# A change to a kernel

A Trainium2 kernel in raw Bass. Each change is traced through the code before it is run; then its result is given, and at the end why.

## The inputs

From the reference program:

~~~python
D_MODEL = 1024
BATCH = 1
SEQ = 1024
DEPTH = 1
DEC_BATCH = 1
DEC_SEQ = 64
PAST_LEN = 512
CHUNK = 64
Q_BLOCK = 128
N_MEM = 256
EPS = 1e-6
BRANCH_W = D_MODEL // 2
N_BRANCH = 3
SB_HEADS = 8
SB_DIM = BRANCH_W // SB_HEADS
SB_W = SB_HEADS * SB_DIM
GLA_HEADS = 4
GLA_DK = 64
GLA_DV = BRANCH_W // GLA_HEADS
GLA_K = GLA_HEADS * GLA_DK
GLA_V = GLA_HEADS * GLA_DV
GLA_RANK = 16
GLA_TAU = 16.0
MEM_HEADS = 4
MEM_DIM = BRANCH_W // MEM_HEADS
MEM_W = MEM_HEADS * MEM_DIM
SPLITS = (SB_W, SB_W, SB_W, GLA_K, GLA_K, GLA_V, GLA_RANK, GLA_V, MEM_W, N_BRANCH * D_MODEL)
IN_W = SB_W * 3 + GLA_K * 2 + GLA_V * 2 + GLA_RANK + MEM_W + N_BRANCH * D_MODEL
N_GROUPS = 4
EXPERTS_PER_GROUP = 8
N_EXPERTS = N_GROUPS * EXPERTS_PER_GROUP
TOP_K = 2
D_EXPERT = D_MODEL // 2
MOE_BLOCK = 128
kernel_name = 'hybrid_stream_sb_gla_hmoe_step'
~~~

The reference program's inputs, by name, type and shape:

~~~text
x_prompt: float32 [1, 1024, 1024]
x_sample: float32 [1, 64, 1024]
mem_prompt: float32 [1, 256, 1024]
cache_sb_k: float32 [1, 1, 512, 8, 64]
cache_sb_v: float32 [1, 1, 512, 8, 64]
state_gla: float32 [1, 1, 4, 64, 128]
cache_mem_k: float32 [1, 1, 256, 4, 128]
cache_mem_v: float32 [1, 1, 256, 4, 128]
norm_mix: float32 [1, 1024]
w_in: float32 [1, 1024, 6672]
w_gla_a2: float32 [1, 16, 256]
b_gla_a: float32 [1, 256]
gla_norm: float32 [1, 512]
norm_mem: float32 [1, 1024]
w_mem_kv: float32 [1, 1024, 1024]
w_branch: float32 [1, 3, 512, 1024]
w_out: float32 [1, 1024, 1024]
norm_ffn: float32 [1, 1024]
w_coarse: float32 [1, 1024, 4]
b_coarse: float32 [1, 4]
w_fine: float32 [1, 4, 1024, 8]
b_fine: float32 [1, 4, 8]
w_e_gate: float32 [1, 32, 1024, 512]
w_e_up: float32 [1, 32, 1024, 512]
w_e_down: float32 [1, 32, 512, 1024]
norm_final: float32 [1024]
~~~

## The kernel

This version passes the check below. Parts that the changes do not touch are left out, as marked.

~~~python
from contextlib import ExitStack
import concourse.bass as bass
from concourse import mybir
F32 = mybir.dt.float32
F32R = mybir.dt.float32r
BF16 = mybir.dt.bfloat16
I32 = mybir.dt.int32
U32 = mybir.dt.uint32
ACT = mybir.ActivationFunctionType
ALU = mybir.AluOpType
AX = mybir.AxisListType
P = 128
D = 1024
KC = D // P
SEQ, DEC = 1024, 64
T = SEQ + DEC
NT = 9
FULL = SEQ // P
GROUPS = [(0, 384), (384, 384), (768, 320)]
WIDE = [(0, 512), (512, 512), (1024, 64)]
PAST, NMEM, CH = 512, 256, 64
EPS = 1e-6
SBH, SBD = 8, 64
BW = 512
# ... lines 25 to 27 left out
RANK, TAU = 16, 16.0
# ... lines 29 to 33 left out
def rows_of(t):
    return P if t < FULL else DEC
# ... lines 36 to 47 left out
    for i, (wh, wl, xh, xl) in enumerate(parts):
        nc.tensor.matmul(out, wl, xh, start=(opens and i == 0), stop=False)
        nc.tensor.matmul(out, wh, xl, start=False, stop=False)
        last = nc.tensor.matmul(out, wh, xh, start=False, stop=(closes and i == len(parts) - 1))
    return last
def build(nc, io, stop_after=99):
# ... lines 54 to 59 left out
    ysd = nc.dram_tensor("expert_rows", (SLOTS, D), F32).ap()
    slot_tok = nc.dram_tensor("slot_token", (SLOTS + 2 * P, 1), I32).ap()
    uid = [0]
    def at(name, shape, dt, off):
        uid[0] += 1
        return nc.alloc_sbuf_tensor_at(f"{name}_{uid[0]}", shape, dt, offset=BASE + off)
    BASE = 16512
    TW = T * 4
    XH, XL = 0, KC * TW
    OS = 2 * KC * TW
    OG, OM = OS + 4 * TW, OS + 8 * TW
    RING = OS + 12 * TW
    CON = RING + 9 * 4096
    R2 = CON + 4096
    END = 212800
    xhi = at("xhi", [P, KC, T], F32R, XH)
    xlo = at("xlo", [P, KC, T], F32R, XL)
# ... lines 77 to 84 left out
    nbias = at("nbias", [P, 64], F32, CON + 2304)
    glrT = at("glrT", [P, T], F32, R2)
    R3 = R2 + TW
    def sems(ctx, prefix, names):
        return [ctx.semaphore(f"{prefix}_{n}") for n in names.split()]
    HW = SBH // 2
    kTh = at("kTh", [P, HW, T], F32R, OG)
    kTl = at("kTl", [P, HW, T], F32R, OG + 4 * TW)
    vn = at("vn", [P, NT, BW], F32, OG + 8 * TW)
    Q0 = OG + 8 * TW + 18432
    qh = [at("qh", [P, T], F32R, Q0 + 2 * TW * i) for i in range(2)]
    ql = [at("ql", [P, T], F32R, Q0 + TW + 2 * TW * i) for i in range(2)]
    qbh = at("qbh", [P, P], F32R, R2 + 49152)
    qbl = at("qbl", [P, P], F32R, CON + 3360)
    assert Q0 + 4 * TW + 1024 <= CON
    whk = at("whk", [P, KC, BW], F32R, Q0)
    kn = at("kn", [P, BW], F32, Q0 + 16384)
    wrk = at("wrk", [P, KC, BW], F32, OS)
    wlk = at("wlk", [P, KC, BW], F32R, OS)
# ... lines 104 to 109 stand in the diff
    ckTl = at("ckTl", [P, 512], F32R, R2 + 6144)
    wrq = at("wrq", [P, KC, P], F32, R2 + 8192)
    wlq = at("wlq", [P, KC, P], F32R, R2 + 8192)
    whq = at("whq", [P, KC, P], F32R, R2 + 12288)
    whv = at("whv", [P, KC, BW], F32R, R2 + 16384)
    wrv = at("wrv", [P, KC, BW], F32, R2 + 32768)
    wlv = at("wlv", [P, KC, BW], F32R, R2 + 32768)
    ATT0, SUF0 = R2 + 16384, R2 + 32768
    attT = [at("attT", [P, 512], F32, SUF0 + 10240 + 2048 * i) for i in range(3)]
    over = at("over", [P, T - DEC], BF16, SUF0 + 8192)
    assert SUF0 + 16384 <= R2 + 49152
    vsh = [at("vsh", [P, 3, BW], F32, Q0 + 2 * TW), at("vsh", [P, 6, BW], F32, OS + TW)]
    cvsh = at("cvsh", [P, 4, P], F32, SUF0 + 6144)
    vcol = at("vcol", [P, HW, NT], F32, CON + 3200)
# ... lines 124 to 130 stand in the diff
    ORDER = ["d", 7, 0, 6, 1, 5, 2, 4, 3]
    QSTEP = [[3, 5, 6]] + [[1, 3, 5]] * (HW - 1)
    CSTEP, SSTEP, LAG = 7, 8, 2
    NP = len(ORDER)
    rounds = [(hp, x) for hp in range(HW) for x in ORDER]
# ... lines 136 to 138 left out
    for t, (hp, x) in enumerate(rounds):
        first = fill[-1][-1] + 1 if fill else 0
        k = PAST + DEC if x == "d" else (x + 1) * P
# ... lines 142 to 155 left out
    for hp in range(HW):
        for i in range(NP):
            if i in QSTEP[hp]:
                events.append(("q", hp + 1, QSTEP[hp].index(i)))
            if i == CSTEP and hp + 1 < HW:
                events.append(("c", hp + 1, 0))
    nth = {e: i for i, e in enumerate(e for e in events if e[:2] != ("q", HW))}
    with ExitStack() as own, Stage(nc) as ctx:
        zz = [own.enter_context(nc.psum_tensor(f"scores{i}", [P, 1024], F32)) for i in range(2)]
        tb = own.enter_context(nc.psum_tensor("turned", [P, 1024], F32))
        mix = own.enter_context(nc.psum_tensor("mixed", [P, 1024], F32))
        half = lambda t, i: t[:, 512 * i:512 * i + 512]
        def extent(t, f):
            x, i = rounds[t][1], fill[t].index(f)
            if x == "d":
                return (DEC, P) if i else (P, 512)
            return P, 256 * min(2, x + 1 - 2 * i)
        OBK, PQ = half(mix, 0), half(mix, 1)
# ... lines 174 to 182 stand in the diff
            ctx, "q", "wq_in ck_in cv_in qwh qwl qprod ckturned pahigh palow glrd qbuilt")
        scored, sdone, scanned, tfilled, tcopied, used, ocopied, overlaid = sems(
            ctx, "sb", "scored sdone scanned tfilled tcopied used ocopied overlaid")
        early_in, late_in, last_in, vcol_in, vdiffed, lastdiffed, cvdiffed, vlast, vzeroed = sems(
# ... lines 187 to 197 left out
        def _(sp):
# ... lines 199 to 202 left out
            def weights(dst, c0, sem):
                for c in range(4):
                    sp.dma_start(dst[:, 2 * c:2 * c + 2, :], w_in_k[:, 2 * c:2 * c + 2, c0:c0 + BW]).then_inc(sem[c], 16)
            def column(x):
                row = vout[x * P + P - 1:x * P + P, :] if x < FULL else vouts[DEC - 1:DEC, :]
                sp.wait_ge(vstored, 16 * x + 16) if x < FULL else sp.wait_ge(vlast, 16)
# ... lines 209 to 215 left out
            def shift(dst, j0, j1, sem):
                sp.dma_start(dst[1:113, :, :], vn[0:112, j0:j1, :]).then_inc(sem, 16)
                sp.dma_start(dst[113:P, :, :], vn[112:P - 1, j0:j1, :]).then_inc(sem, 16)
                i0 = max(j0, 1)
                sp.dma_start(dst[0:1, i0 - j0:, :], vn[P - 1:P, i0 - 1:j1 - 1, :]).then_inc(sem, 16)
# ... lines 221 to 225 left out
            for t in range(NT):
# ... lines 227 to 229 left out
                if t + 2 == NT:
                    sp.wait_ge(normed, NT)
                    sp.dma_start(wrq[:, :, :], w_in_k[:, :, C_SQ:C_SQ + P]).then_inc(wq_in, 16)
# ... lines 233 to 236 left out
                sp.wait_ge(kcopied, t + 1)
                sp.dma_start(kout[t * P:t * P + P, :] if t < FULL else kouts[:, :], kn[0:r, :]).then_inc(kstored, 16)
# ... lines 239 to 241 left out
                sp.wait_ge(vcopied, t + 1)
                sp.dma_start(vout[t * P:t * P + P, :] if t < FULL else vouts[:, :],
                             vn[0:r, t, :]).then_inc(vstored if t < FULL else vlast, 16)
            last = vsh[1][:, 5, :]
            sp.dma_start(last[1:49, :], vn[0:48, FULL, :]).then_inc(last_in, 16)
            sp.dma_start(last[49:DEC, :], vn[48:DEC - 1, FULL, :]).then_inc(last_in, 16)
            sp.dma_start(last[0:1, :], cvf[PAST - 1:PAST, :]).then_inc(last_in, 16)
            cache_load(0)
            def q_load(b):
                c0 = C_SQ + b * P if b < HW else C_LR if b == HW else C_GQ
                sp.wait_ge(qprod, 3 * b)
                sp.dma_start(wrq[:, :, :], w_in_k[:, :, c0:c0 + P]).then_inc(wq_in, 16)
            q_load(1)
            column(FULL)
            for hp in range(HW - 1):
                sp.wait_ge(used, fill[NP * hp][-1] + 1)
                sp.dma_start(cks[:, :, :], ckd[:, :, (hp + 1) * P:(hp + 2) * P]).then_inc(ck_in, 16)
                sp.dma_start(cvs[:, :, :], cvd[:, :, (hp + 1) * P:(hp + 2) * P]).then_inc(cv_in, 16)
                cache_load(hp + 1)
                q_load(hp + 2)
            sp.wait_ge(kstored, 16 * NT)
# ... lines 263 to 269 stand in the diff
            q_load(HW + 1)
        @block.gpsimd
        def _(pool):
            nc.gpsimd.memset(ones[:, :], 1.0)
            nc.gpsimd.memset(ident[:, :], 0.0)
# ... lines 275 to 282 left out
            pool.sem_inc(const, 1)
            def cache_differ(hp):
                pool.wait_ge(cv_in, 64 * hp + 64)
                nc.gpsimd.tensor_tensor(cvs[:, :, :], cvsh[:, :, :], cvs[:, :, :], ALU.subtract).then_inc(cvdiffed, 1)
            pool.wait_ge(masks, 1)
            for q in (qbh, qbl):
                for u in range(2):
                    pool.drain()
# ... lines 291 to 296 stand in the diff
            pool.wait_ge(vprod, NT)
            nc.gpsimd.memset(over[:, 0:T - DEC - P], 0.0)
            nc.gpsimd.memset(cvsh[0:1, 0, :], 0.0)
            pool.drain()
            nc.gpsimd.affine_select(out=over[:, T - DEC - P:T - DEC], in_=ones[:, :], compare_op=ALU.is_ge, fill=0.0,
                                    base=0, pattern=[[1, P]], channel_multiplier=-1)
            pool.drain()
            pool.sem_inc(overlaid, 1)
            pool.wait_ge(vlast, 16)
            pool.wait_ge(last_in, 48)
            nc.gpsimd.tensor_tensor(vn[0:DEC, FULL, :], shifted(FULL)[0:DEC, :], vn[0:DEC, FULL, :],
                                    ALU.subtract).then_inc(lastdiffed, 1)
            for hp in range(HW):
                cache_differ(hp)
        @block.tensor
        def _(pe):
            def turn_x(t):
                r = rows_of(t)
                pe.wait_ge(normed, t + 1)
                for q in range(2):
                    if t:
                        pe.wait_ge(xlow, 2 * t - 1 + q)
                    for k in range(4):
                        kk = 4 * q + k
                        last = nc.tensor.transpose(half(zz[0], q)[:, k * P:k * P + r],
                                                   xn[0:r, kk * P:(kk + 1) * P], ident[0:r, 0:r])
                    last.then_inc(xturned, 1)
            def keep(count):
# ... lines 325 to 337 stand in the diff
                last.then_inc(prod, 1)
            def turn_k(t):
                r = rows_of(t)
                pe.wait_ge(kcopied, t + 1)
                if t:
                    pe.wait_ge(klow, t)
                for hp in range(HW):
                    last = nc.tensor.transpose(OBK[:, hp * P:hp * P + r], kn[0:r, hp * P:(hp + 1) * P], ident[0:r, 0:r])
                last.then_inc(kturned, 1)
            def free_pq(e):
                i = events.index(e)
                if i and events[i - 1] in nth:
                    pe.wait_ge(palow, nth[events[i - 1]] + 1)
                elif i:
                    pe.wait_ge(glrd, events[i - 1][2] + 1)
            def query(b, g):
# ... lines 354 to 359 stand in the diff
                pe.wait_ge(ck_in, 16 * hp + 16)
                if hp:
                    free_pq(("c", hp, 0))
                else:
                    pe.wait_ge(vcopied, FULL)
# ... lines 365 to 396 left out
            def turn(t, f):
                hp, x = rounds[t]
                bank = half(tb, f % 2)
# ... lines 400 to 403 left out
                if x == "d":
                    src = sfx[unit[t][0]]
# ... lines 406 to 416 left out
            def average(t, f):
                hp, x = rounds[t]
                i = fill[t].index(f)
                src = attT[f % 3]
# ... lines 421 to 429 left out
                for j in range(2 * i, min(2 * i + 2, x + 1)) if x != "d" else (range(4) if i == 0 else [4]):
                    for u in range(2):
                        U = slice(64 * u, 64 * u + 64)
                        V = slice(hp * P + 64 * u, hp * P + 64 * u + 64)
# ... lines 434 to 436 left out
                        elif j < 4:
                            last = nc.tensor.matmul(OBK[U, 0:DEC], cvs[:, j, U], src[:, j * P + 64 * u:j * P + 64 * u + 64],
                                                    start=(j == 0), stop=False, skip_group_check=True)
                        else:
                            last = nc.tensor.matmul(OBK[U, 0:DEC], vn[0:DEC, FULL, V], src[0:DEC, U],
# ... lines 442 to 450 left out
            keep(6)
            K = lambda t: natural(t, whk, wlk, kwl, half(zz[1], t % 2), kcopied, kprod)
            V = lambda t: natural(t, whv, wlv, vwl, half(tb, t % 2), vcopied, vprod)
            for t in range(NT):
# ... lines 455 to 464 stand in the diff
            pe.wait_ge(klow, NT)
            pe.wait_ge(vcopied, NT)
            for t in range(NR + LAG):
                hp, i = t // NP, t % NP
# ... lines 469 to 490 left out
        def _(act):
# ... lines 492 to 502 left out
            def x_high(t):
                r = rows_of(t)
                for q in range(2):
                    act.wait_ge(xturned, 2 * t + q + 1)
                    nc.scalar.activation(xhi[:, 4 * q:4 * q + 4, t * P:t * P + r], bycol(half(zz[0], q))[:, :, 0:r],
                                         ACT.Copy).then_inc(xhigh, 1)
            def w_high(dst, src, sem, c, done):
                act.wait_ge(sem[c], 16)
                nc.scalar.activation(dst[:, 2 * c:2 * c + 2, :], src[:, 2 * c:2 * c + 2, :], ACT.Copy).then_inc(done, 1)
            def k_copy(t):
                act.wait_ge(kprod, t + 1)
                if t:
# ... lines 515 to 521 stand in the diff
                nc.scalar.activation(kTh[:, :, t * P:t * P + r], bycol(OBK)[:, :, 0:r], ACT.Copy).then_inc(khigh, 1)
            def q_split(b):
                act.wait_ge(wq_in, 16 * b + 16)
                if b:
                    act.wait_ge(qprod, 3 * b)
                nc.scalar.activation(whq[:, :, :], wrq[:, :, :], ACT.Copy).then_inc(qwh, 1)
            def q_high(b, g):
                c0, n = GROUPS[g]
                act.wait_ge(qprod, 3 * b + place_in_block(b, g) + 1)
                if b < HW:
                    if b == 1:
                        act.wait_ge(vdiffed, FULL)
                    last = nc.scalar.activation(qh[b % 2][:, c0:c0 + n], PQ[:, 0:n], ACT.Copy, scale=SBD ** -0.5)
                    if g == 2:
                        if b:
                            act.wait_ge(scored, unit[NP * (b - 1)][-1] + 1)
                        for u in range(2):
                            R = slice(64 * u, 64 * u + 64)
                            last = nc.scalar.activation(qbh[R, R], PQ[R, SEQ - c0:n], ACT.Copy, scale=SBD ** -0.5)
                    last.then_inc(pahigh, 1)
                else:
# ... lines 543 to 548 stand in the diff
            def scores_of(n):
                z, k = zz[lane(n)], keys[n]
                return z[:, :].rearrange("p (b c) -> p b c", b=2)[:, :, 0:k // 2] if k > 576 else z[:, 0:k]
            def rest(t):
                for n in unit[t]:
# ... lines 554 to 557 left out
            def evacuate(t, f):
# ... lines 559 to 562 left out
                nc.scalar.activation(attT[f % 3][0:r, 0:w], half(tb, f % 2)[0:r, 0:w], ACT.Copy).then_inc(tcopied, 1)
# ... lines 564 to 610 left out
        def _(ve):
            def invert(t):
                r = rows_of(t)
                ve.wait_ge(squared, t + 1)
                nc.vector.tensor_scalar(stat[0:r, 1:2], stat[0:r, 0:1], EPS, None, ALU.add)
# ... lines 616 to 622 left out
            def x_low(t):
                r = rows_of(t)
                for q in range(2):
                    ve.wait_ge(xhigh, 2 * t + q + 1)
                    nc.vector.tensor_tensor(xlo[:, 4 * q:4 * q + 4, t * P:t * P + r], bycol(half(zz[0], q))[:, :, 0:r],
                                            xhi[:, 4 * q:4 * q + 4, t * P:t * P + r].bitcast(F32),
                                            ALU.subtract).then_inc(xlow, 1)
            def w_low(dst, src, hi, c, high, done):
                ve.wait_ge(high, c + 1)
                nc.vector.tensor_tensor(dst[:, 2 * c:2 * c + 2, :], src[:, 2 * c:2 * c + 2, :],
                                        hi[:, 2 * c:2 * c + 2, :].bitcast(F32), ALU.subtract).then_inc(done, 1)
# ... lines 634 to 640 stand in the diff
                    ve.wait_ge(vstored, 16 * FULL)
                    ve.wait_ge(early_in, 48)
                elif j == 2:
                    ve.wait_ge(late_in, 48)
                nc.vector.tensor_tensor(vn[:, j, :], shifted(j), vn[:, j, :], ALU.subtract).then_inc(vdiffed, 1)
            def k_low(t):
                r = rows_of(t)
                ve.wait_ge(khigh, t + 1)
                nc.vector.tensor_tensor(kTl[:, :, t * P:t * P + r], bycol(OBK)[:, :, 0:r],
# ... lines 650 to 655 stand in the diff
                if b < HW:
                    ve.wait_ge(pahigh, nth["q", b, g] + 1)
                    last = nc.vector.scalar_tensor_tensor(out=ql[b % 2][:, c0:c0 + n], in0=PQ[:, 0:n], scalar=SBD ** -0.5,
                                                          in1=qh[b % 2][:, c0:c0 + n].bitcast(F32), op0=ALU.mult,
                                                          op1=ALU.subtract)
                    if g == 2:
                        for u in range(2):
                            R = slice(64 * u, 64 * u + 64)
                            last = nc.vector.scalar_tensor_tensor(out=qbl[R, R], in0=PQ[R, SEQ - c0:n], scalar=SBD ** -0.5,
                                                                  in1=qbh[R, R].bitcast(F32), op0=ALU.mult,
                                                                  op1=ALU.subtract)
                    last.then_inc(palow, 1)
            def c_low(hp):
                ve.wait_ge(pahigh, nth["c", hp, 0] + 1)
                nc.vector.tensor_tensor(ckTl[:, :], ckbank(hp), ckTh[:, :].bitcast(F32), ALU.subtract).then_inc(palow, 1)
# ... lines 671 to 680 left out
            def collect(t):
# ... lines 682 to 687 left out
                nc.vector.tensor_scalar(o_sb[:, hp, c0:c0 + w], OBK[:, 0:w], vcol[:, hp, j:j + 1], None, ALU.add).then_inc(ocopied, 1)
            ve.wait_ge(const, 1)
            nc.vector.tensor_scalar(neverd[0:DEC, :], below[0:DEC, 0:DEC], -1.0, 1e30, ALU.add, ALU.mult)
            nc.vector.tensor_scalar(neverd[DEC:P, :], below[DEC:P, DEC:P], -1.0, 1e30, ALU.add, ALU.mult)
            nc.vector.memset(nbias[:, :], 0.0)
            nc.vector.tensor_copy(identb[:, :], ident[:, :]).then_inc(masks, 1)
# ... lines 694 to 705 left out
            for t in range(NT):
                if t + 1 < NT:
                    x_low(t + 1)
                if t + 2 < NT:
# ... lines 710 to 715 stand in the diff
                k_low(t)
                if t + 2 == NT:
                    q_split(0)
            for j in range(4):
                differ(j)
            q_low(0, 0)
            differ(4)
# ... lines 723 to 766 left out
    S = at("S", [P, 19, P], F32, o2 + 6144)
# ... lines 768 to 784 left out
    G, E = [la, bs], [tt, qr]
# ... lines 786 to 793 left out
    with ExitStack() as own, Stage(nc) as ctx:
        pj2, qk, ub, ob = [own.enter_context(nc.psum_tensor(n, [P, 1024], F32)) for n in ("gproj", "gpair", "gupd", "gout")]
        QB = [qk[:, 0:512], qk[:, 512:1024], ub[:, 0:512], ub[:, 512:1024], qk[:, 0:512]]
        TB, VB = ob[:, 0:512], [ob[:, 512:1024], qk[:, 512:1024], ub[:, 0:512]]
        half = lambda t, i: t[:, 512 * i:512 * i + 512]
        both = lambda t: t[:, :].rearrange("p (h c) -> p h c", h=2)
        ctx.held += [w2_in, biases, gains]
        consts, g_in0, g_in1, g_in2, g_high, g_low, projected, drained, ranked, shifted, ln_done, scanned, grown, \
            qd_ready, kd_ready, ke_ready, turned, copied, paired, masked, updated, advanced, attended, squared, summed, logd, \
            rooted, normed, siged, siled, stored, st_in = sems(
# ... lines 804 to 806 left out
        row0, row1, mgain_in, msquared, mrooted, mnormed, mturned, mhigh, mlow, cache_in, scored, peaked, expd, scaled, \
            tturned, tcopied, outed, out_read, mstored = sems(
# ... lines 809 to 820 left out
        rbanks = [half(qk, 0), half(qk, 1), half(ub, 0)]
# ... lines 822 to 876 left out
        def _(pool):
            nc.gpsimd.memset(keep[:, :], 1.0)
            nc.gpsimd.tensor_tensor(osq[:, 0, 0:P], above[:, :], ident[:, :], ALU.add)
# ... lines 880 to 886 left out
            pool.drain()
            nc.gpsimd.tensor_copy(cmask[:, :], osq[:, 0, 0:P])
            pool.drain()
            pool.sem_inc(consts, 1)
# ... lines 891 to 901 stand in the diff
                memory = BLOCKS[b][0] in ("mk", "mv")
                c0, n = (0, NMEM) if memory else GROUPS[g]
                wh, wl = (ghi[b % 2], glo[b % 3]) if b else (whq, wlq)
                if b:
# ... lines 906 to 910 left out
                high = (lambda k: mhi[k // 4][:, k % 4, :]) if memory else (lambda k: xhi[:, k, c0:c0 + n])
                low = (lambda k: mlo[k // 4][:, k % 4, :]) if memory else (lambda k: xlo[:, k, c0:c0 + n])
                last = three_pass(nc, half(pj2, j % 2)[:, 0:n], [
                    (wh[:, k, :], wl[:, k, :], high(k), low(k)) for k in range(k0, k1)], k0 == 0, k1 == KC)
                if k1 == KC:
                    last.then_inc(projected, 1)
            def turn(p, kind, g):
# ... lines 918 to 928 left out
                src = ke if kind == "k" else vT[(3 * (2 * p + "ab".index(kind)) + g) % 4]
# ... lines 930 to 935 left out
            def pair(p, t):
# ... lines 937 to 1007 left out
            def memory_head(h):
# ... lines 1009 to 1024 left out
                def weigh(g):
                    c0, n = WIDE[g]
                    pe.wait_ge(tcopied, 7 * h + [4, 6, 7][g])
                    src = mn if g < 2 else cm
# ... lines 1029 to 1118 left out
        def _(act):
            nc.scalar.preload_act_table_set("natural_log_exp_and_others")
            def w_high(b):
                act.wait_ge(g_in[b % 3], 16 * ((b - 1) // 3) + 16)
                nc.scalar.activation(ghi[b % 2][:, :, :], graw[b % 3][:, :, :], ACT.Copy).then_inc(g_high, 1)
            def drain(j):
                b, g = units[j]
                kind, i = BLOCKS[b]
                c0, n = (0, NMEM) if kind in ("mk", "mv") else GROUPS[g]
                act.wait_ge(projected, j + 1)
                scale = 1.0
                if kind == "q":
                    if i:
                        act.wait_ge(qd_ready, 1)
                    dst, scale = qr[:, c0:c0 + n], CH ** -0.5
                elif kind == "k":
                    if i:
                        act.wait_ge(turned, 3)
                    dst = ke[:, c0:c0 + n]
                elif kind == "v":
                    vi = 3 * i + g
                    if vi >= 4:
                        act.wait_ge(turned, [3, 12][(vi - 4) // 6] + (vi - 4) % 6 + 1)
                    dst = vT[vi % 4][:, 0:n]
                elif kind == "mq":
                    dst, scale = mqT[:, c0:c0 + n], P ** -0.5
                    act.wait_ge(mnormed, 2)
                elif kind in ("mk", "mv"):
                    dst = (mkT if kind == "mk" else mvT)[:, :]
                elif kind == "gate":
                    dst = sg[g][:, 0:n]
                else:
                    if i < 2:
                        act.wait_ge(qd_ready, 2)
                        act.wait_ge(ke_ready, 2)
                    else:
                        act.wait_ge(siled, i - 1)
                    dst = G[i % 2][:, c0:c0 + n]
                nc.scalar.activation(dst, half(pj2, j % 2)[:, 0:n], ACT.Copy, scale=scale).then_inc(drained, 1)
# ... lines 1158 to 1212 left out
            def memory_high(t):
                for q in range(2):
                    act.wait_ge(mturned, 2 * t + q + 1)
                    nc.scalar.activation(mhi[q][:, :, t * P:(t + 1) * P], fours(QB[2 * t + q]), ACT.Copy).then_inc(mhigh, 1)
            def memory_head(h):
# ... lines 1218 to 1235 left out
                for g, (c0, n) in enumerate(WIDE):
                    act.wait_ge(outed, 3 * h + g + 1)
                    nc.scalar.activation(o_mem[:, h, c0:c0 + n], VB[g][:, 0:n], ACT.Copy).then_inc(out_read, 1)
# ... lines 1239 to 1279 left out
        def _(ve):
            nc.vector.memset(stat[:, 10:11], EPS)
            ve.drain()
            def w_low(b):
                ve.wait_ge(g_high, b)
                nc.vector.tensor_tensor(glo[b % 3][:, :, :], graw[b % 3][:, :, :], ghi[b % 2][:, :, :].bitcast(F32),
                                        ALU.subtract).then_inc(g_low, 1)
# ... lines 1287 to 1291 left out
            def scan(p):
# ... lines 1293 to 1298 left out
                nc.vector.tensor_tensor(blk(la[:, :]), blk(bs[:, :])[:, :, CH - 1:CH].to_broadcast([P, NCH, CH]),
                                        blk(bs[:, :]), ALU.subtract).then_inc(scanned, 1)
# ... lines 1301 to 1314 left out
            def copy(p, kind, g):
# ... lines 1316 to 1321 left out
                dst, src = ken if kind == "k" else gvn, half(ub, e % 2)
# ... lines 1323 to 1334 left out
            def advance(p, t):
# ... lines 1336 to 1340 left out
                for u in range(rows_of(t) // CH):
                    c = 2 * t + u
                    src, dst = (c, c + 1) if c < 16 else (17, 18)
                    ve.drain()
                    nc.vector.scalar_tensor_tensor(out=S[:, dst, :], in0=S[:, src, :], scalar=dec[:, p, c:c + 1],
                                                   in1=half(ub, u)[:, 0:P], op0=ALU.mult, op1=ALU.add).then_inc(advanced, 1)
# ... lines 1347 to 1354 left out
            def silu(h):
# ... lines 1356 to 1361 left out
                ve.sem_inc(siled, 1)
# ... lines 1363 to 1395 left out
            def memory_low(t):
                for q in range(2):
                    ve.wait_ge(mhigh, 2 * t + q + 1)
                    nc.vector.tensor_tensor(mlo[q][:, :, t * P:(t + 1) * P], fours(QB[2 * t + q]),
                                            mhi[q][:, :, t * P:(t + 1) * P].bitcast(F32), ALU.subtract).then_inc(mlow, 1)
            def memory_head(h):
# ... lines 1402 to 1416 left out
                def turn(q):
                    ve.wait_ge(tturned, 7 * h + 3 + q)
                    n = 2 * P if q < 4 else DEC
                    src = TB.rearrange("p (m c) -> p m c", m=2)[:, :, 0:n]
                    nc.vector.tensor_copy(pT[:, :, 2 * q * P:2 * q * P + n], src).then_inc(tcopied, 1)
# ... lines 1422 to 1561 left out
    pair = at("pair", [P, NT, 2], F32, f + 3168)
# ... lines 1563 to 1575 left out
    RAW, HI = 8, 6
# ... lines 1577 to 1629 left out
    with Stage(nc) as ctx:
        g_in0, g_in1, b_in0, b_in1, g_high, g_low, b_high, b_low, o_high, o_low, projected, gated, branched, weighed, \
            merged, cleared = sems(ctx, "mx", "g_in0 g_in1 b_in0 b_in1 g_high g_low b_high b_low o_high o_low projected "
                                   "gated branched weighed merged cleared")
        wo_in = sems(ctx, "wo", "0 1 2 3 4 5 6 7")
        router_in, gain_in, wo_high, wo_low, x0, x1, thigh, tlow, mixed, hdone, sq_done, rooted, ndone, hturned, ncopied, \
            logged, picked, ranked, taken, placed, listed, filled, consts, kept0, kept1, expd, counted, found, again, halved, offset, gained, lastcopied, asked = sems(
# ... lines 1637 to 1639 left out
        named, f0, f1, xturned, xhigh, xlow, used, high, lowed, silued, multiplied, gturned, hhigh, hlow, emptied, s0, s1, lefthalf, halfout, \
            *loaded = sems(ctx, "x", "named f0 f1 xturned xhigh xlow used high lowed silued multiplied gturned hhigh hlow "
                           "emptied s0 s1 lefthalf halfout " + " ".join(f"l{i}" for i in range(RAW)))
        more_t, more_in, more_g, more_u, more_d, more_turned, more_copied, more_hidden, more_silued, more_mult, more_hturned, \
            more_hcopied, more_down, more_read, more_out, passed = sems(
                ctx, "o", "t in g u d turned copied hidden silued mult hturned hcopied down read out passed")
        norm_in, diagonal, summed, added, inverted, finished, returned, closed, written, part_sum, part_square, eps_added = sems(
# ... lines 1647 to 1677 left out
        def _(sp):
# ... lines 1679 to 1714 left out
            def body(b, e):
                sp.wait_ge(more_down, b + 1)
                sp.sem_inc(passed, 1)
# ... lines 1718 to 1733 left out
        def _(pool):
# ... lines 1735 to 1745 left out
            for b in range(OVER):
                pool.wait_ge(branched, 3 * b + 3)
                dst = ysd[b * P + NE * P:b * P + NE * P + P, :].rearrange("p (a c) -> p a c", c=256)
                pool.dma_start(dst, nil[:, :].unsqueeze(1).to_broadcast([P, D // 256, 256])).then_inc(cleared, 16)
# ... lines 1750 to 1766 left out
            pool.sem_inc(consts, 1)
# ... lines 1768 to 1776 left out
            for n in range(NE):
# ... lines 1778 to 1781 left out
                if n == 0:
                    pool.sem_inc(asked, 1)
# ... lines 1784 to 1795 left out
            def body(b, e):
                pool.wait_ge(more_down, b + 1)
                pool.sem_inc(passed, 1)
                pool.dma_start(tcur[:, :], slot_tok[bass.ds(b * P + NE * P, P), :]).then_inc(more_t, 16)
                pool.wait_ge(more_t, 16 * b + 16)
                pool.sem_inc(passed, 1)
# ... lines 1802 to 1815 left out
        def _(pe):
# ... lines 1817 to 1836 left out
            def project(n, half, k0, k1):
# ... lines 1838 to 1847 left out
                for k in range(k0, k1):
                    if n == 0 and half == 0:
                        pe.wait_ge(wo_low, k + 1)
                    if n == FULL:
                        pair, out = tile_h[u][:, k, 0:2 * DEC], hbanks[u][half][:, :]
# ... lines 1853 to 1947 left out
            def turn_x(n):
                pe.wait_ge(fetched[n % 2], 16 * (n // 2) + 16)
                for q in range(2):
                    if n:
                        pe.wait_ge(xlow, 2 * n - 1 + q)
# ... lines 1953 to 1957 left out
            def up(n, kind, bank):
                if n:
                    pe.wait_ge(silued if kind == "g" else multiplied, n)
                for h in range(2):
                    q = place[kind, n, h]
                    pe.wait_ge(xlow, 2 * n + 1 + h)
                    pe.wait_ge(lowed, q + 1)
                    wh, wl = fours(hig[q % HI]), fours(low[q % RAW])
# ... lines 1966 to 1979 left out
            def down(n, h0=0, h1=2):
# ... lines 1981 to 1983 left out
                for h in range(h0, h1):
                    q = place["d", n, h]
                    pe.wait_ge(lowed, q + 1)
                    wh, wl = twos(hig[q % HI]), twos(low[q % RAW])
                    for c in range(2):
                        bank, cols = ([Z0, Z1] if n < NE - 1 else [PA, PB])[c], slice(c * 512, c * 512 + 512)
# ... lines 1990 to 2014 left out
            pe.sem_inc(more_down, 1)
# ... lines 2016 to 2043 left out
            pe.sem_inc(closed, 1)
# ... lines 2045 to 2058 left out
        def _(act):
            def w_high(i):
                u = i % 2
                act.wait_ge(g_in[u], 16 * (i // 2))
                nc.scalar.activation(ghi[u][:, :, :], graw[u][:, :, :], ACT.Copy).then_inc(g_high, 1)
            def wb_high(i):
                u = i % 2
                act.wait_ge(b_in[u], 16 * (i // 2) + 16)
                nc.scalar.activation(bhi[u][:, :, :], braw[u][:, :, :], ACT.Copy).then_inc(b_high, 1)
            def o_split(n):
                if n:
                    act.wait_ge(branched, 3 * KC * n)
                for c in range(4):
                    nc.scalar.activation(ohi[:, c, :], branch[n][:, c, :], ACT.Copy).then_inc(o_high, 1)
            def sigmoid(i):
                for g, (c0, m) in enumerate(GROUPS):
# ... lines 2075 to 2078 left out
                    src = gbanks[g] if i else sg[g]
                    nc.scalar.activation(gate_of(i, g)[:, 0:m], src[:, 0:m], ACT.Sigmoid).then_inc(gated, 1)
            def wo_split(k):
                act.wait_ge(wo_in[k], 16)
                nc.scalar.activation(woh[k][:, :], wor[k][:, :], ACT.Copy).then_inc(wo_high, 1)
            def tile_high(n):
# ... lines 2085 to 2090 left out
                nc.scalar.activation(tile_h[u][:, :, 0:rows], mixT[:, :, n * P:n * P + rows], ACT.Copy).then_inc(thigh, 1)
# ... lines 2092 to 2100 left out
            def half_square():
                act.wait_ge(hdone, 2 * FULL + 1)
                nc.scalar.activation(wide(xt[0][0:DEC, 0:512]), hlast[0:DEC, 0:4, :], ACT.Square, scale=D ** -0.5,
                                     accum_out=partial[0:DEC, :]).then_inc(halved, 1)
            def norm_last():
# ... lines 2106 to 2116 left out
                nc.scalar.activation(nrow[0][R, :], nrow[0][R, :], ACT.Copy, scale=rms[R, FULL:NT]).then_inc(ndone, 1)
            def n_copy(n):
                rows = rows_of(n)
                for q in range(2 if n < FULL else 1):
# ... lines 2121 to 2125 left out
                    nc.scalar.activation(nT[:, 4 * q:4 * q + 4, 0:rows],
                                         [A0, A1][q][:, :].rearrange("p (k t) -> p k t", k=4)[:, :, 0:rows],
                                         ACT.Copy).then_inc(ncopied, 1)
            def split_high(q):
# ... lines 2130 to 2138 left out
                nc.scalar.activation(hig[q % HI][:, :], raw[q % RAW][:, :], ACT.Copy).then_inc(high, 1)
# ... lines 2140 to 2188 left out
            def x_high(n):
                for q in range(2):
                    act.wait_ge(xturned, 2 * n + q + 1)
                    nc.scalar.activation(xeh[n % 2][:, 4 * q:4 * q + 4, :].rearrange("p a b -> p (a b)"),
                                         [A0, A1][q][:, :], ACT.Copy).then_inc(xhigh, 1)
# ... lines 2194 to 2198 left out
            def h_high(n):
                act.wait_ge(gturned, n + 1)
                nc.scalar.activation(hth[n % 2][:, :, :].rearrange("p a b -> p (a b)"), TB[:, :], ACT.Copy).then_inc(hhigh, 1)
# ... lines 2202 to 2210 left out
            def last_out():
# ... lines 2212 to 2214 left out
                nc.scalar.activation(ye[n % 2][:, 0:512], PA[:, :], ACT.Copy).then_inc(halfout, 1)
# ... lines 2216 to 2218 left out
                nc.scalar.activation(ye[n % 2][:, 512:D], PB[:, :], ACT.Copy).then_inc(emptied, 1)
# ... lines 2220 to 2244 left out
            act.sem_inc(more_read, 1)
            act.sem_inc(more_out, 16)
            def body(b, e):
# ... lines 2248 to 2254 left out
                act.sem_inc(passed, 1)
                act.dma_start(ysd[bass.ds(b * P + NE * P, P), :], yex[:, :]).then_inc(more_out, 16)
                act.wait_ge(more_out, 16 * b + 32)
                act.sem_inc(passed, 1)
# ... lines 2259 to 2261 left out
            act.sem_inc(written, 1)
# ... lines 2263 to 2289 left out
        def _(ve):
            def w_low(i):
                u = i % 2
                ve.wait_ge(g_high, i - 1)
                nc.vector.tensor_tensor(glo[u][:, :, :], graw[u][:, :, :], ghi[u][:, :, :].bitcast(F32),
                                        ALU.subtract).then_inc(g_low, 1)
            def wb_low(i):
                u = i % 2
                ve.wait_ge(b_high, i + 1)
                nc.vector.tensor_tensor(blo[u][:, :, :], braw[u][:, :, :], bhi[u][:, :, :].bitcast(F32),
                                        ALU.subtract).then_inc(b_low, 1)
# ... lines 2301 to 2584 left out
            def add(t):
# ... lines 2586 to 2638 left out
    arrays, io = {}, {}
# ... lines 2640 to 2642 left out
        io[name] = nc.dram_tensor(f"in_{name}_dram", a.shape, _mybir.dt.from_np(a.dtype), kind="ExternalInput").ap()
# ... lines 2644 to 2648 left out
~~~

## The check

Each version is built for the chip and then run in the instruction-level simulator with its race detector on. The run must end, and the outputs must be finite and agree with the reference within bounds. A version can fail by a data race, a semaphore race, a deadlock, NaN or inf, wrong values, a read of memory that it has not written, or a refusal by the build. The simulator fills memory that was never written with NaN and refuses most reads of bytes that still belong to an earlier tile. The race detector takes semaphore waits and drains, with what follows from them, as order. Queue order serves between TensorE's matmuls and transposes, except in the row-tile case below; on another engine it does not order a compute instruction's write after an earlier compute instruction's read, whatever the distance. It also counts as data races, when nothing orders them, two engines on one PSUM bank and 32-partition quadrant, reads included; two matmuls from different row tiles of one tiling mode into one bank and quadrant; and two Pool instructions in which different Q7 cores both read or both write the same 16 partitions, the cores being counted from each operand's start partition. A wait on an engine's compute instruction covers its earlier compute instructions. Most reads of SBUF or PSUM bytes last written under another tensor's name are refused, padding included.

## Change 1, to the kernel above

~~~diff
--- before.py
+++ after.py
@@ -104,6 +104,7 @@
     gmix = at("gmix", [P, D], F32, R2)
     xn = at("xn", [P, D], F32, R2 + 4096)
     xt = at("xt", [P, D], F32, R2 + 8192)
+    xpair = at("xpair", [P, KC, P], F32R, R2 + 4096)
     cks = at("cks", [P, 4, P], F32, R2)
     cvs = at("cvs", [P, 4, P], F32, R2 + 2048)
     ckTh = at("ckTh", [P, 512], F32R, R2 + 4096)
@@ -124,7 +125,7 @@
     shifted = lambda j: vsh[j // 3 > 0][:, j - 3 * (j // 3 > 0), :]
     neverd = at("neverd", [P, DEC], BF16, CON + 2816)
     identb = at("identb", [P, P], BF16, CON + 2944)
-    w2c = [at("w2c", [RANK, P], F32, CON - 1024 + 512 * p) for p in range(2)]
+    w2c = [at("w2c", [2 * RANK, P], F32, CON - 1024 + 512 * p) for p in range(2)]
     bat = at("bat", [P, 2], F32, R2 + 49664)
     gnt = at("gnt", [P, 4], F32, R2 + 49696)
     w2_in, biases, gains = [nc.alloc_semaphore(name=f"gl_{n}") for n in ("w2_in", "biases", "gains")]
@@ -174,9 +175,9 @@
         ckbank = lambda hp: PQ if hp else half(tb, 1)
         place_in_block = lambda b, g: [1, 2, 0][g] if b == 0 else g
         gain_in, x_in, const, squared, inverted, rooted, normed, xturned, xhigh, xlow, kwh, kwl, vwh, vwl, \
-            kprod, vprod, kcopied, vcopied, kturned, khigh, klow, kstored, vstored, masks = sems(
+            kprod, vprod, kcopied, vcopied, kturned, khigh, klow, kstored, vstored, masks, khalf, xpacked = sems(
                 ctx, "kv", "gain_in x_in const squared inverted rooted normed xturned xhigh xlow kwh kwl vwh vwl kprod vprod "
-                "kcopied vcopied kturned khigh klow kstored vstored masks")
+                "kcopied vcopied kturned khigh klow kstored vstored masks khalf xpacked")
         wk_in = sems(ctx, "wk", "0 1 2 3")
         wv_in = sems(ctx, "wv", "0 1 2 3")
         wq_in, ck_in, cv_in, qwh, qwl, qprod, ckturned, pahigh, palow, glrd, qbuilt = sems(
@@ -263,7 +264,9 @@
             sp.wait_ge(vstored, 16 * FULL)
             sp.wait_ge(vlast, 16)
             for p in range(2):
-                sp.dma_start(w2c[p][:, :], io["w_gla_a2"][0, :, p * P:(p + 1) * P]).then_inc(w2_in, 16)
+                for u in range(2):
+                    sp.dma_start(w2c[p][u * RANK:(u + 1) * RANK, :],
+                                 io["w_gla_a2"][0, :, p * P:(p + 1) * P]).then_inc(w2_in, 16)
             with nc.allow_non_contiguous_dma(reason="a few hundred scalars, once"):
                 sp.dma_start(bat[:, :], io["b_gla_a"][0, :].rearrange("(h p) -> p h", p=P)).then_inc(biases, 16)
                 sp.dma_start(gnt[:, :], io["gla_norm"][0, :].rearrange("(h p) -> p h", p=P)).then_inc(gains, 16)
@@ -291,6 +294,11 @@
                     last = nc.gpsimd.tensor_copy(q[64 * u:64 * u + 64, 64 - 64 * u:128 - 64 * u],
                                                  nbias[64 * u:64 * u + 64, :])
             last.then_inc(qbuilt, 1)
+            pool.wait_ge(xlow, 2 * NT)
+            for dst, src in ((xpair[:, :, 0:DEC], xhi), (xpair[:, :, DEC:P], xlo)):
+                last = nc.gpsimd.tensor_copy(dst, src[:, :, SEQ:T].bitcast(F32))
+                pool.drain()
+            pool.sem_inc(xpacked, 1)
             pool.wait_ge(kcopied, NT)
             pool.drain()
             nc.gpsimd.memset(vsh[0][0:1, 0, :], 0.0).then_inc(vzeroed, 1)
@@ -325,13 +333,21 @@
                 for _ in range(count):
                     nc.tensor.transpose(OBK[:, 0:P], ident[:, :], ident[:, :])
             def natural(t, wh, wl, split, bank, copied, prod):
-                c0 = min(t * P, T - P)
-                pe.wait_ge(xlow, 2 * t + 2)
+                c0 = t * P
+                if t < FULL:
+                    pe.wait_ge(xlow, 2 * t + 2)
+                else:
+                    pe.wait_ge(xpacked, 1)
                 if t >= 2:
                     pe.wait_ge(copied, t - 1)
                 for k in range(KC):
                     if t == 0 and k % 2 == 0:
                         pe.wait_ge(split, k // 2 + 1)
+                    if t == FULL:
+                        pair = xpair[:, k, :]
+                        nc.tensor.matmul(bank, pair, wl[:, k, :], start=(k == 0), stop=False)
+                        last = nc.tensor.matmul(bank, pair, wh[:, k, :], start=False, stop=(k == KC - 1))
+                        continue
                     nc.tensor.matmul(bank, xhi[:, k, c0:c0 + P], wl[:, k, :], start=(k == 0), stop=False)
                     nc.tensor.matmul(bank, xlo[:, k, c0:c0 + P], wh[:, k, :], start=False, stop=False)
                     last = nc.tensor.matmul(bank, xhi[:, k, c0:c0 + P], wh[:, k, :], start=False, stop=(k == KC - 1))
@@ -354,6 +370,12 @@
                 c0, n = GROUPS[g]
                 pe.wait_ge(qwl, b + 1)
                 free_pq(("q", b, g))
+                if b == HW:
+                    for k in range(KC):
+                        nc.tensor.matmul(PQ[:, 0:n], whq[:, k, :], xlo[:, k, c0:c0 + n], start=(k == 0), stop=False)
+                        last = nc.tensor.matmul(PQ[:, 0:n], whq[:, k, :], xhi[:, k, c0:c0 + n], start=False, stop=(k == KC - 1))
+                    last.then_inc(qprod, 1)
+                    return
                 three_pass(nc, PQ[:, 0:n], [(whq[:, k, :], wlq[:, k, :], xhi[:, k, c0:c0 + n], xlo[:, k, c0:c0 + n])
                                             for k in range(KC)]).then_inc(qprod, 1)
             def turn_cache(hp):
@@ -455,10 +477,10 @@
                 K(t)
                 if t + 1 < NT:
                     turn_x(t + 1)
-                else:
+                V(t)
+                if t + 1 == NT:
                     query(0, 2)
                     turn_cache(0)
-                V(t)
                 turn_k(t)
             query(0, 0)
             pe.wait_ge(masks, 1)
@@ -515,7 +537,10 @@
                     act.wait_ge(kturned, t)
                     act.wait_ge(kstored, 16 * t)
                 src = half(zz[1], t % 2)
-                nc.scalar.activation(kn[0:rows_of(t), :], src if t < FULL else src[P - DEC:P, :], ACT.Copy).then_inc(kcopied, 1)
+                if t < FULL:
+                    nc.scalar.activation(kn[:, :], src, ACT.Copy).then_inc(kcopied, 1)
+                else:
+                    nc.scalar.activation(kn[0:DEC, :], src[0:DEC, :], ACT.Copy).then_inc(khalf, 1)
             def k_high(t):
                 r = rows_of(t)
                 act.wait_ge(kturned, t + 1)
@@ -543,6 +568,8 @@
                     nc.scalar.activation(glrT[:, c0:c0 + n], PQ[:, 0:n], ACT.Copy).then_inc(glrd, 1)
             def c_high(hp):
                 act.wait_ge(ckturned, hp + 1)
+                if hp == 0:
+                    act.wait_ge(vprod, NT)
                 nc.scalar.activation(ckTh[:, :], ckbank(hp), ACT.Copy).then_inc(pahigh, 1)
             def view(n, ap):
                 return ap.rearrange("p (b c) -> p b c", b=2) if keys[n] > 576 else ap
@@ -634,7 +661,15 @@
             def v_copy(t):
                 ve.wait_ge(vprod, t + 1)
                 src = half(tb, t % 2)
-                nc.vector.tensor_copy(vn[0:rows_of(t), t, :], src if t < FULL else src[P - DEC:P, :]).then_inc(vcopied, 1)
+                if t < FULL:
+                    nc.vector.tensor_copy(vn[:, t, :], src).then_inc(vcopied, 1)
+                else:
+                    nc.vector.tensor_copy(vn[0:DEC, t, :], src[0:DEC, :])
+                    ve.drain()
+                    nc.vector.tensor_tensor(vn[0:DEC, t, :], vn[0:DEC, t, :], src[DEC:P, :], ALU.add).then_inc(vcopied, 1)
+            def k_add():
+                ve.wait_ge(khalf, 1)
+                nc.vector.tensor_tensor(kn[0:DEC, :], kn[0:DEC, :], half(zz[1], FULL % 2)[DEC:P, :], ALU.add).then_inc(kcopied, 1)
             def differ(j):
                 if j == 0:
                     ve.wait_ge(vzeroed, 1)
@@ -650,6 +685,10 @@
                                         kTh[:, :, t * P:t * P + r].bitcast(F32), ALU.subtract).then_inc(klow, 1)
             def q_split(b):
                 ve.wait_ge(qwh, b + 1)
+                if b == HW:
+                    nc.vector.tensor_tensor(whq[:, :, RANK:2 * RANK], wrq[:, :, 0:RANK], whq[:, :, 0:RANK].bitcast(F32),
+                                            ALU.subtract).then_inc(qwl, 1)
+                    return
                 nc.vector.tensor_tensor(wlq[:, :, :], wrq[:, :, :], whq[:, :, :].bitcast(F32), ALU.subtract).then_inc(qwl, 1)
             def q_low(b, g):
                 c0, n = GROUPS[g]
@@ -710,6 +749,7 @@
                     invert(t + 2)
                     norm(t + 2)
                 if t + 1 == NT:
+                    k_add()
                     q_low(0, 2)
                     c_low(0)
                 v_copy(t)
@@ -891,11 +931,11 @@
         @block.tensor
         def _(pe):
             def rank(p):
-                pe.wait_ge(w2_in, 32)
+                pe.wait_ge(w2_in, 64)
                 if p:
                     pe.wait_ge(shifted, p)
                 for g, (c0, n) in enumerate(WIDE):
-                    last = nc.tensor.matmul(rbanks[g][:, 0:n], w2c[p][:, :], glrT[0:RANK, c0:c0 + n], start=True, stop=True)
+                    last = nc.tensor.matmul(rbanks[g][:, 0:n], w2c[p][:, :], glrT[0:2 * RANK, c0:c0 + n], start=True, stop=True)
                 last.then_inc(ranked, 1)
             def unit(j, k0=0, k1=KC):
                 b, g = units[j]
~~~

### Trace

1. Hunks in order.
- a. New F32R `xpair` [128, 8, 128] at `R2 + 4096`.
- b. `w2c` grows from 16 to 32 partitions.
- c. New semaphores `khalf`, `xpacked`.
- d. SP loads `w2c[p]` twice; `w2_in` reaches 64.
- e. Pool copies `xhi`/`xlo` columns 1024:1088 into `xpair`, then increments `xpacked`.
- f. `natural` at t = 8 uses `xpair` as the stationary operand.
- g. `query(4, g)` becomes two passes on `whq`.
- h. `V(8)` moves ahead of `query(0, 2)` and `turn_cache(0)`.
- i. `k_copy(8)` copies `src[0:DEC]` and increments `khalf`.
- j. `c_high(0)` waits `vprod >= 9`.
- k. `v_copy(8)` adds the two PSUM halves; new `k_add`.
- l. `q_split(4)` writes the low part into `whq[:, :, 16:32]`.
- m. `k_add()` is called at t = 8.
- n. `rank` contracts over 32 rows and waits for 64.

2. Bytes of `xpair`. 8 × 128 × 4 = 4096 bytes, from R2+4096 to R2+8192. This is all of `xn`, `ckTh` (4096 to 6144) and `ckTl` (6144 to 8192).
- Does Pool overwrite `xn` under a reader? The last printed reader is `turn_x(8)`. It increments `xturned` to 18, `x_high(8)` raises `xhigh` to 18 and `x_low(8)` raises `xlow` to 18. Pool waits `xlow >= 2 * NT` = 18, which closes it.
- Does `c_high(0)` overwrite `xpair` under PE? Its readers are `K(8)` and `V(8)`, and `vprod` = 9 comes from the last matmul of `V(8)`. The added `act.wait_ge(vprod, NT)` covers both. `ckturned >= 1` now also follows `V(8)` on PE.
- `c_low(0)` writes `ckTl` after `pahigh` from `c_high(0)`, so it inherits that order.
- Both halves, 0:64 and 64:128, are written under the name `xpair` for all 8 k before `xpacked`.

3. The Pool copies. Both operands are in SBUF, start at partition 0 and span 128 partitions, so each Q7 core serves the same 16 partitions in both. A `pool.drain()` follows each copy, and `sem_inc(xpacked)` follows the second drain. The `q` copies before them are not separated by a drain, but they read `nbias` and write `qbh` (R2+49152) and `qbl` (CON+3360), which are disjoint bytes. The sources were written by `x_high(8)` and `x_low(8)` with r = 64, columns 1024:1088, both under `xlow` = 18. An fp32 source with an F32R destination on Pool is not new; the printed `q` copy already writes F32R from the F32 `nbias` there. The Trainium skill does not say more about that conversion.

4. `natural(8)`. The stationary operand is [128, 128] and the output fills 128 partitions × 512 fp32, one bank. Partitions 0:64 hold xhi·(wl+wh) and 64:128 hold xlo·(wl+wh). Their sum is the three-pass value plus the small lo·lo term. Only k = 0's first matmul has `start=True`. `copied >= 7` guards bank reuse from t = 6, as before. `c0 = t * P` equals the old `min` for t ≤ 7 (896 < 960).

5. Cycle test at t = 8.
- PE runs `K(8)` (needs `xpacked`), `V(8)`, `query(0, 2)`, `turn_cache(0)`, `turn_k(8)` (needs `kcopied` 9).
- `xpacked` needs `xlow` = 18, which DVE gives in trip 7 after `turn_x(8)` in PE's trip 7. Pool's earlier printed waits are only `masks`.
- DVE trip 8 runs `k_add` (needs `khalf`, hence `kprod` 9, `kturned` 8, `kstored` 128), `q_low(0, 2)`, `c_low(0)`, `v_copy(8)`, `k_low(8)`.
- `query(0, 2)` needs `qwl` = 1 from trip 7. `turn_cache(0)` needs `vcopied` = 8 from trip 7.
- ACT's call order is left out. `khalf` is issued where `kcopied` 9 was, and `kcopied` 9 follows it by the first DVE instruction of trip 8 that is printed, which waits on nothing else. The printed lines form no cycle.

6. PSUM banks.
- `K(8)` writes `half(zz[1], 0)`. ACT reads quadrants 0-1 after `kprod` 9. `k_add` reads quadrants 2-3 after `khalf`, so it follows both PE and ACT. `kn` is written by ACT, then updated by DVE under the same wait.
- `kcopied` counts 8 from ACT, then 1 from DVE. The ninth follows `khalf`, which ACT issues after its eight increments, so waits on 9 (SP store, `turn_k(8)`, Pool) have one meaning. PE reuses `zz[1]` only after `turn_k(8)`.
- `V(8)` writes `half(tb, 0)`, and `turn_cache(0)` writes `half(tb, 1)`, last read by `v_copy(7)` under `vcopied >= FULL`. `c_high(0)` reads bank 1 of `tb` while `v_copy(8)` reads bank 0: different banks.
- In `v_copy(8)`, `ve.drain()` orders the copy before the add, and `vcopied` 9 rides on the add.

7. Are the two adds legal? Each has one SBUF input from partition 0 and one PSUM input from partition 64. The Trainium skill, "VectorE: DVE Perf Modes", says the back end refuses differing start partitions among SBUF inputs, and the hang condition needs two SBUF inputs in different quadrants. Each add has one SBUF input and one PSUM input, so neither condition is met. The earlier `v_copy(8)` already moved PSUM 64:128 to SBUF 0:64. The mixed start remains a build risk that the printed lines cannot fully settle.

8. `q_split(4)` on DVE. It reads `whq[:, :, 0:16]` and writes `whq[:, :, 16:32]`, disjoint, after `qwh >= 5`, which ACT issues after `qprod >= 12`. PE waits `qwl >= 5`. `PQ` rows 0:16 hold hi·x and rows 16:32 hold lo·x. `q_high` copies all 128 rows to `glrT`. `rank` sums 32 rows against `w2c` duplicated, giving w2·(hi+lo)·x. Columns 32:128 of `whq` stay finite and unused rows ignore them.

9. `wrq`/`wlq` share R2+8192. For b = 4 `wlq` is no longer written, and `query(4, g)` returns before reading it. Does `q_load(5)` overwrite `wrq` under DVE's read? It waits `qprod >= 15`, which follows `qwl >= 5`. ACT's `q_split(5)` rewrites `whq` after the same `qprod >= 15`. For b = 5 the full `wlq` is written, and stage two reads that. `qprod` still rises once per group.

10. `w2c`. The bytes per partition stay 512. Partitions 16:32 at CON−1024 lie past `Q0 + 4 * TW` by the assert, but inside `kn` (Q0+16384 to Q0+18432; with 4·TW = 17408, CON−1024 ≥ Q0+17408). The loads follow `kstored >= 144`, which follows `kcopied` 9, and the existing loads to partitions 0:16 use the same place in SP's stream. PE's `turn_k(8)` read of `kn` is covered by `used`, waited in the loop above. The four DMAs write disjoint partitions or bytes, and the only printed wait is the full 64.

11. Weighing. No printed line leads to a certain fault. The riskiest new access is `c_high(0)` and `c_low(0)` overwriting `xpair`, closed by `act.wait_ge(vprod, NT)` with `V(8)` moved ahead of `turn_cache(0)`. A refusal of the mixed-partition adds or of the Pool F32R copy is possible but unsupported. The forecast is a pass.

Verdict before the run: it passes the check (chance of passing: 74 in 100).

### Result

The version failed with a data race.

~~~text
RaceCondition: Serialization hazard (Pool instruction with Q7 core 0 reading SBUF partitions 64-79 then Pool instruction with Q7 core 4 reading SBUF partitions 64-79): the earlier instruction is Pool instruction #14 and engine Pool is only synchronized with Pool instructions through #13 when the current instruction issues; two Q7 cores both reading, or both writing, the same 16 SBUF partitions at the same time can corrupt data and hang the Pool engine (seen on trn2 hardware). Make the Pool engine wait for the earlier instruction's completion before it issues the current one.
Earlier instruction:
I-326 :  PL TensorCopy out=[dt.float32r@qbl_21_69_set+8192:[[128, 64], [1, 64]]] in=[dt.float32@nbias_11_59_set+4096:[[64, 64], [1, 64]]]  update:S[q_qbuilt]++1
Current instruction:
I-328 :  PL TensorCopy wait:S[kv_xlow]>=18 out=[dt.float32r@xpair_29_77_set:[[1024, 128], [128, 8], [1, 64]]] in=[dt.float32@xhi_1_49_set+1024:[[8704, 128], [1088, 8], [1, 64]]] 
~~~

## Trying a fix

The message sets two Pool copies side by side. #14 is the last `qbl` copy, u = 1: it reads `nbias[64:128]`, and its cores count from partition 64, so core 0 reads 64-79. The current one is the first `xpair` copy: it reads `xhi` from partition 0, so core 4 reads 64-79. In the `q` loop each `pool.drain()` precedes its copy, so none follows #14. The added `pool.wait_ge(xlow, 2 * NT)` waits on DVE, and nothing there waits for #14. Before the change `pool.wait_ge(kcopied, NT)` and a drain followed. Step 3 saw the missing drain but judged by disjoint bytes alone. The repair needs completion of #14 before the first `xpair` copy: one drain after the wait. Both added copies already have drains behind them, and the memset keeps its own.

~~~diff
--- before.py
+++ after.py
@@ -296,4 +296,5 @@
             last.then_inc(qbuilt, 1)
             pool.wait_ge(xlow, 2 * NT)
+            pool.drain()
             for dst, src in ((xpair[:, :, 0:DEC], xhi), (xpair[:, :, DEC:P], xlo)):
                 last = nc.gpsimd.tensor_copy(dst, src[:, :, SEQ:T].bitcast(F32))
~~~

The drain completes #14, and with it the writes to `qbh` and `qbl`, before any core starts on `xhi`; the drains inside the loop separate the rest. It waits only for Pool's own work and changes no count or byte, so it can close no cycle. What remains is a fault hidden behind this one: the mixed-partition adds, the joint use of `kcopied`, or the doubled `w2c`. Their printed orders hold, so a pass is likely. Chance of passing: 85 in 100.

The patched version passed the check.

The run confirms the cause and the one added line; the patched version was not run on a chip. The drain removes the fault and leaves the change whole. `pool.wait_ge(qbuilt, 1)` in the same place would name the same completion. The printed Pool lines show no second place to mend.

## Why change 1 failed

The check's rule decides: two Pool instructions in which different Q7 cores both read, or both write, the same 16 partitions need a completion between them, whatever the bytes, the cores being counted from each operand's start partition. The hazard is real on trn2. The Trainium skill, "GPSIMD Engine Reference", says that consecutive Pool instructions are no barrier between cores. Until the insertion, the drain before the `vsh` memset stood between the `q` copies and every Pool instruction printed after them in this stage.

The trace in hindsight. Step 3 quoted the very pair and closed it by "disjoint bytes". It applied the core count only to the operands of the new copies, not to the printed slice `nbias[64 * u:64 * u + 64, :]` beside them. The outputs fall under the same rule: the last `q` copy writes `qbl` from partition 64, and the first new copy writes `xpair` from partition 0. Step 11 consequently said that no printed line leads to a certain fault, and ranked the `xpair` overwrite as the riskiest access. The build risks of steps 3, 7 and 11, the F32R Pool copy and the mixed-partition adds, stand in the patched version, so the build accepts them. The counts of steps 2 and 9 hold.

To carry over. When a Pool instruction is inserted after another with no drain or wait on its completion between them, compare the start partitions of what both read, and of what both write: a slice starting at partition 64 beside one that starts at 0 and reaches past partition 64 puts different Q7 cores on the same 16 partitions by the check's count, even for two reads of unrelated tensors.
